# A change to a kernel

A Trainium2 kernel in Tile for eight cores. Each change is traced through the code before it is run; then its result is given, and at the end why.

## The inputs

From the reference program:

~~~python
D_MODEL = 2048
BATCH = 1
SEQ = 512
DEPTH = 1
DA_HEADS = 4
DA_QK_DIM = 64
DA_V_DIM = 128
Q_BLOCK = 128
HG_HEADS = 6
HG_K_DIM = 128
HG_V_DIM = 128
HG_CHUNK = 16
NSA_HEADS = 6
NSA_KV_HEADS = 2
NSA_GROUP = NSA_HEADS // NSA_KV_HEADS
NSA_DIM = 128
CMP_LEN = 32
CMP_STRIDE = 16
CMP_HIDDEN = 256
SLC_BLOCK = 64
SLC_TOPK = 16
SLC_Q_BLOCK = 64
WINDOW = 512
WIN_Q_BLOCK = 128
FORCE_BONUS = 1.0e4
D_A = DA_HEADS * DA_V_DIM
D_B = HG_HEADS * HG_V_DIM
D_C = NSA_HEADS * NSA_DIM
D_MIX = D_A + D_B + D_C
D_FF = ((8 * D_MODEL // 3 + 255) // 256) * 256
IN_SIZES = (
    DA_HEADS * 2 * DA_QK_DIM, DA_HEADS * 2 * DA_QK_DIM, D_A,
    HG_HEADS * HG_K_DIM, HG_HEADS * HG_K_DIM, D_B, D_B,
    D_C,
    NSA_KV_HEADS * NSA_DIM, NSA_KV_HEADS * NSA_DIM,
    NSA_KV_HEADS * NSA_DIM, NSA_KV_HEADS * NSA_DIM,
    NSA_KV_HEADS * NSA_DIM, NSA_KV_HEADS * NSA_DIM,
    NSA_HEADS * 3,
)
D_IN = sum(IN_SIZES)
kernel_name = "hymba_diffattn_hgrn2_nsa_trunk"
~~~

The reference program's inputs, by name, type and shape, before any split over the cores:

~~~text
x: bfloat16 [1, 512, 2048]
attn_norm: bfloat16 [1, 2048]
w_in: bfloat16 [1, 2048, 6930]
da_lam_q1: bfloat16 [1, 64]
da_lam_k1: bfloat16 [1, 64]
da_lam_q2: bfloat16 [1, 64]
da_lam_k2: bfloat16 [1, 64]
da_norm: bfloat16 [1, 4, 128]
hg_gamma: bfloat16 [1, 768]
hg_norm: bfloat16 [1, 6, 128]
nsa_pe_k: bfloat16 [1, 32, 128]
nsa_pe_v: bfloat16 [1, 32, 128]
nsa_ck_w1: bfloat16 [1, 4096, 256]
nsa_ck_w2: bfloat16 [1, 256, 128]
nsa_cv_w1: bfloat16 [1, 4096, 256]
nsa_cv_w2: bfloat16 [1, 256, 128]
w_out: bfloat16 [1, 2048, 2048]
ffn_norm: bfloat16 [1, 2048]
w_gate: bfloat16 [1, 2048, 5632]
w_up: bfloat16 [1, 2048, 5632]
w_down: bfloat16 [1, 5632, 2048]
final_norm: bfloat16 [2048]
~~~

## The kernel

This version passes the check below.

~~~python
import numpy as np
import ml_dtypes
from concourse import mybir
import concourse.bass as bass
ALU = mybir.AluOpType
ACT = mybir.ActivationFunctionType
AX = mybir.AxisListType
BF = mybir.dt.bfloat16
F32 = mybir.dt.float32
U8 = mybir.dt.uint8
RG = [list(range(8))]
ALL = ("core_a", "core_b", "hbm")
NEG = -1.0e30
EPS = 1e-6
def input_shard_spec():
    return {
        "nsa_pe_k": (None, ALL, None),
        "nsa_pe_v": (None, ALL, None),
        "nsa_ck_w1": (None, ALL, None),
        "nsa_cv_w1": (None, ALL, None),
        "w_out": (None, None, ALL),
        "ffn_norm": (None, ALL),
        "w_gate": (None, None, ALL),
        "w_up": (None, None, ALL),
        "w_down": (None, ALL, None),
    }
def _constants():
    i = np.arange(128)
    u, t = i[:, None], i[None, :]
    c = {}
    lev = []
    lmask = [(u == t)]
    for l in range(7):
        same = (u >> l) == (t >> l)
        right = ((t >> l) & 1) == 1
        lev.append(same & np.where(right, u <= t, u > t))
        lmask.append(((u >> (l + 1)) == (t >> (l + 1))) & (((u >> l) & 1) == 0) & right)
    incl, suff = (u <= t), (u > t)
    same_tok = (u % 16) == (t % 16)
    c["cb"] = np.concatenate(
        [np.eye(128), np.ones((128, 128))] + lev + [incl, suff, same_tok], axis=1
    ).astype(ml_dtypes.bfloat16)
    c["lm"] = np.stack(lmask, 1).reshape(128, 1024).astype(np.uint8)
    pm = np.zeros((8, 128, 512 + 64 + 64), np.float32)
    pf = np.zeros((8, 128, 8), np.float32)
    for core in range(8):
        p, br = core % 2, (core // 2) % 2
        for s, blk in enumerate((p, 3 - p)):
            q = blk * 128 + i
            k0 = 0 if s == 0 else 256
            keys = k0 + np.arange(256)
            pm[core, :, 256 * s:256 * s + 256] = np.where(keys[None, :] <= q[:, None], 0, NEG)
            ends = np.arange(32) * 16 + 31
            ok = ends[None, :] <= q[:, None]
            ok[:, 31] = False
            pm[core, :, 512 + 32 * s:544 + 32 * s] = np.where(ok, 0, NEG)
            pm[core, :, 576 + 32 * s:608 + 32 * s] = ok
            pf[core, :, s] = np.where(q < 511, 0.0, 1e30) if br else 1e30
            pf[core, :, 2 + s] = (511 - q) if br else 0
        pf[core, :, 4] = 1 - br
        pf[core, :, 5] = br
    c["pm"] = pm.astype(ml_dtypes.bfloat16)
    c["pf"] = pf
    return c
def kernel(tc, ins, outs):
    nc = tc.nc
    V, S, T, G = nc.vector, nc.scalar, nc.tensor, nc.gpsimd
    out = outs[0]
    C = _constants()
    d_cb = nc.inline_tensor(C["cb"], name="c_cb")
    d_lm = nc.inline_tensor(C["lm"], name="c_lm")
    d_pm = nc.inline_tensor(C["pm"], name="c_pm")
    d_pf = nc.inline_tensor(C["pf"], name="c_pf")
    pid = nc.sync.partition_id()
    pv = nc.vector.partition_id()
    par = nc.sync.snap(pid % 2)
    hh = nc.sync.snap(pid % 6)
    aa = nc.sync.snap(pid // 2)
    gg = nc.sync.snap(pid // 4)
    jb = nc.sync.snap((pid // 2) % 2)
    from contextlib import ExitStack
    es = ExitStack()
    with tc.block(schedule_with_timeline_sim=True), es:
        cp = es.enter_context(tc.sbuf_pool(name="const", bufs=1))
        wk = es.enter_context(tc.sbuf_pool(name="work", bufs=1))
        ld = nc.sync.dma_start
        def lda(out_, in_, after):
            first = out_[0:1]
            last = after[0:1]
            while len(first.shape) > 2:
                first = first[:, 0]
            while len(last.shape) > 2:
                last = last[:, 0]
            ld(out=first[:, 0:1], in_=last[:, 0:1])
            ld(out=out_, in_=in_)
        def gather(dst, src):
            with tc.collective(replica_groups=RG, shared_outs=[dst], sems=1) as cc:
                (recv,) = cc.sems
                inc = cc.remote_dma_broadcast_einops(dst, src, remote_sem=recv, repeat="R p f -> S p R f")
                cc.wait_inc(recv, inc, acquire=[dst])
        def gather2(*pairs):
            with tc.collective(replica_groups=RG, shared_outs=[d for d, _ in pairs], sems=len(pairs)) as cc:
                incs = [cc.remote_dma_broadcast_einops(d, sr, remote_sem=sem, repeat="R p f -> S p R f") for (d, sr), sem in zip(pairs, cc.sems)]
                for (d, _), sem, inc in zip(pairs, cc.sems, incs):
                    cc.wait_inc(sem, inc, acquire=[d])
        xb = wk.tile([128, 4, 2048], BF, name="xb", tag="X")
        cb = cp.tile([128, 128 * 12], BF, name="cb")
        ld(out=cb[:, 0:128], in_=d_cb[:, 0:128])
        gat = cp.tile([16, 128], BF, name="gat")
        ld(out=gat[:], in_=ins["attn_norm"][0].rearrange("(k p) -> k p", p=128))
        xv = ins["x"][0].rearrange("(b p) c -> p b c", p=128)
        for c0, c1 in ((0, 256), (256, 512), (512, 1024), (1024, 1536), (1536, 2048)):
            ld(out=xb[:, :, c0:c1], in_=xv[:, :, c0:c1])
        ident = cb[:, 0:128]
        ones = cb[:, 128:256]
        lev = cb[:, 256:256 + 896]
        incl = cb[:, 1152:1280]
        suff = cb[:, 1280:1408]
        samet = cb[:, 1408:1536]
        wi = ins["w_in"][0].rearrange("(k p) c -> p k c", p=128)
        wp = es.enter_context(tc.sbuf_pool(name="wp", bufs=1, side="right"))
        w_a = wp.tile([128, 16, 530], BF, name="w_a", tag="SA")
        w_c = wp.tile([128, 16, 512], BF, name="w_c", tag="SB")
        w_q = wp.tile([128, 16, 512], BF, name="w_q", tag="SC")
        w_v = wp.tile([128, 16, 256], BF, name="w_v", tag="SD")
        ld(out=w_a[:, :, 0:128], in_=wi[:, :, bass.ds(hh * 128 + 1536, 128)])
        ld(out=w_a[:, :, 128:146], in_=wi[:, :, 6912:6930])
        ld(out=w_a[:, :, 274:402], in_=wi[:, :, bass.ds(aa * 128 + par * 512 + 512, 128)])
        ld(out=w_a[:, :, 402:530], in_=wi[:, :, bass.ds(jb * 512 + gg * 128 + par * 256 + 5888, 128)])
        ld(out=w_a[:, :, 146:274], in_=wi[:, :, bass.ds(hh * 128 + 2304, 128)])
        ld(out=cb[:, 128:], in_=d_cb[:, 128:])
        w1 = cp.tile([128, 2, 4, 256], BF, name="w1")
        pe4 = cp.tile([4, 2, 128], BF, name="pe4")
        for n, (a, pe) in enumerate((("nsa_ck_w1", "nsa_pe_k"), ("nsa_cv_w1", "nsa_pe_v"))):
            ld(out=w1[:, n], in_=ins[a][0].rearrange("(l p) c -> p l c", p=128))
            ld(out=pe4[:, n], in_=ins[pe][0])
        pm = cp.tile([128, 640], BF, name="pm")
        ld(out=pm[:], in_=d_pm[bass.ds(pid, 1)].rearrange("o p c -> (o p) c"))
        pf = cp.tile([128, 8], F32, name="pf")
        ld(out=pf[:], in_=d_pf[bass.ds(pid, 1)].rearrange("o p c -> (o p) c"))
        lamv = cp.tile([128, 4, 64], BF, name="lamv")
        for n, a in enumerate(("da_lam_q1", "da_lam_k1", "da_lam_q2", "da_lam_k2")):
            ld(out=lamv[:, n, :], in_=ins[a][0:1, :].to_broadcast([128, 64]))
        dan = cp.tile([128, 1], BF, name="dan")
        ld(out=dan[:], in_=ins["da_norm"][0, bass.ds(aa, 1), :].rearrange("o p -> p o"))
        ld(out=w_c[:], in_=wi[:, :, 5376:5888])
        ld(out=w_q[:, :, 0:128], in_=wi[:, :, bass.ds(aa * 128, 128)])
        lda(w_q[:, :, 128:512], wi[:, :, bass.ds(gg * 384 + 4608, 384)], w_q[:, :, 0:128])
        lm = cp.tile([128, 8, 128], U8, name="lm")
        ld(out=lm[:], in_=d_lm[:, :].rearrange("p (l t) -> p l t", l=8))
        wgs, wus, wdr = ins["w_gate"][0], ins["w_up"][0], ins["w_down"][0]
        chain = []
        def ldc(out_, in_):
            lda(out_, in_, chain[-3])
            chain.append(out_)
        epsT = cp.tile([128, 1], F32, name="epsT")
        V.memset(epsT[:], EPS)
        mhalf = cp.tile([128, 4], F32, name="mhalf")
        G.memset(mhalf[:], -0.5)
        S.preload_act_table_set("natural_log_exp_and_others")
        onesf = cp.tile([128, 128], F32, name="onesf")
        V.memset(onesf[:], 1.0)
        identf = cp.tile([128, 128], F32, name="identf")
        V.tensor_copy(out=identf[:], in_=ident)
        sametf = cp.tile([128, 128], F32, name="sametf")
        V.tensor_copy(out=sametf[:], in_=samet)
        pp = es.enter_context(tc.psum_pool(name="pp", bufs=2))
        r = wk.tile([128, 4], F32, name="r")
        ssq = wk.tile([128, 4], F32, name="ssq")
        junk = wk.tile([128, 2048], BF, name="junk", tag="JC")
        junk2 = wk.tile([128, 2048], BF, name="junk2", tag="J")
        def rsqrt_mean(dst, src, n, rows=128):
            S.activation(out=dst, in_=src, func=ACT.Ln, bias=epsT[0:rows], scale=1.0 / n)
            S.activation(out=dst, in_=dst, func=ACT.Exp, scale=-0.5)
        hT = wk.tile([128, 16, 512], BF, name="hT", tag="hT")
        gatf = wk.tile([128, 16], F32, name="gatf")
        pga = pp.tile([128, 16], BF, name="pga", tag="tr", bufs=1)
        T.transpose(pga[:], gat[:], ident[0:16, 0:16])
        V.tensor_copy(out=gatf[:], in_=pga[:])
        for k in range(16):
            pt = pp.tile([128, 4, 128], BF, name="pt", tag="w", bufs=4)
            for b in range(4):
                T.transpose(pt[:, b, :], xb[:, b, 128 * k:128 * k + 128], ident)
            if k % 2 == 0:
                V.tensor_scalar(out=hT[:, k, :], in0=pt[:].rearrange("p b t -> p (b t)"), scalar1=gatf[:, k:k + 1], scalar2=None, op0=ALU.mult)
            else:
                S.activation(out=hT[:, k, :], in_=pt[:].rearrange("p b t -> p (b t)"), func=ACT.Copy, scale=gatf[:, k:k + 1])
        for b in range(4):
            if b % 2 == 0:
                S.activation(out=junk[:], in_=xb[:, b, :], func=ACT.Square, accum_out=ssq[:, b:b + 1])
            else:
                V.scalar_tensor_tensor(out=junk2[:], in0=xb[:, b, :], scalar=1.0, in1=xb[:, b, :], op0=ALU.mult, op1=ALU.mult, accum_out=ssq[:, b:b + 1])
        rsqrt_mean(r[:], ssq[:], 2048)
        f = wk.tile([128, 4, 128], F32, name="f", tag="f")
        gts = wk.tile([128, 4, 18], F32, name="gts")
        for b in range(4):
            ps = pp.tile([128, 146], F32, name="psf", tag="pj")
            for k in range(16):
                T.matmul(ps[:], lhsT=hT[:, k, 128 * b:128 * b + 128], rhs=w_a[:, k, 0:146], start=k == 0, stop=k == 15)
            V.tensor_scalar(out=f[:, b, :], in0=ps[:, 0:128], scalar1=r[:, b:b + 1], scalar2=None, op0=ALU.mult)
            S.activation(out=gts[:, b, :], in_=ps[:, 128:146], func=ACT.Copy, scale=r[:, b:b + 1])
        prb = pp.tile([128, 512], F32, name="prb", tag="pj")
        for b in range(4):
            dg = wk.tile([128, 128], F32, name="dg", tag="dg", bufs=2)
            V.tensor_scalar(out=dg[:], in0=identf[:], scalar1=r[:, b:b + 1], scalar2=None, op0=ALU.mult)
            T.matmul(prb[:, 128 * b:128 * b + 128], lhsT=onesf[:], rhs=dg[:], start=True, stop=True)
        rbc = wk.tile([128, 512], F32, name="rbc")
        S.copy(out=rbc[:], in_=prb[:])
        ysend = cp.tile([128, 768], BF, name="ysend")
        ysn = cp.tile([128, 768], BF, name="ysn")
        fa = wk.tile([128, 4, 128], F32, name="fa", tag="fa")
        fl = wk.tile([128, 4, 128], F32, name="fl", tag="fl")
        lf = wk.tile([128, 4, 128], F32, name="lf", tag="lf")
        lhi = wk.tile([128, 4, 128], BF, name="lhi", tag="lhi")
        llo = wk.tile([128, 4, 128], BF, name="llo", tag="llo")
        key = wk.tile([128, 4, 128], BF, name="key", tag="key")
        V.scalar_tensor_tensor(out=fa[:], in0=f[:], scalar=-1.0, in1=f[:], op0=ALU.mult, op1=ALU.max)
        S.activation(out=fl[:], in_=fa[:], func=ACT.Exp, scale=-1.0)
        S.activation(out=fl[:], in_=fl[:], func=ACT.Ln, bias=1.0)
        V.scalar_tensor_tensor(out=lf[:], in0=f[:], scalar=0.0, in1=fl[:], op0=ALU.min, op1=ALU.subtract)
        V.tensor_copy(out=lhi[:], in_=lf[:])
        V.tensor_tensor(out=llo[:], in0=lf[:], in1=lhi[:], op=ALU.subtract)
        V.tensor_tensor(out=fa[:], in0=lf[:], in1=f[:], op=ALU.subtract)
        S.activation(out=key[:], in_=fa[:], func=ACT.Exp)
        qhg = wk.tile([128, 512], BF, name="qhg")
        qda = wk.tile([128, 2, 256], BF, name="qda")
        qns = wk.tile([128, 3, 256], BF, name="qns")
        G.memset(qda[:], 0.0)
        def proj_d(dst, wt, col, quse):
            n = 256 if quse else 512
            ps = pp.tile([128, n], F32, name="psd", tag="pj")
            src = hTq if quse else hT
            for k in range(16):
                T.matmul(ps[:], lhsT=wt[:, k, col:col + 128], rhs=src[:, k, :], start=k == 0, stop=k == 15)
            V.tensor_tensor(out=dst, in0=ps[:], in1=(rbq if quse else rbc)[:], op=ALU.mult)
        xs = wk.tile([128, 2, 512], BF, name="xs", tag="xs")
        xr = wk.tile([128, 2, 8, 512], BF, name="xr", tag="X")
        for n in range(2):
            proj_d(xs[:, n], w_a, 274 + 128 * n, False)
        gather2((xr[:, 0], xs[:, 0]), (xr[:, 1], xs[:, 1]))
        proj_d(qhg[:], w_a, 146, False)
        kT = wk.tile([128, 512], BF, name="kT")
        pk = pp.tile([128, 4, 128], BF, name="pk", tag="tr", bufs=1)
        for b in range(4):
            T.transpose(pk[:, b, :], key[:, b, :], ident)
        S.copy(out=kT[:], in_=pk[:].rearrange("p b t -> p (b t)"))
        lda(w_v[:, :, 0:128], wi[:, :, bass.ds(hh * 128 + 3072, 128)], w_q[:, :, 0:128])
        w2 = cp.tile([128, 2, 2, 128], BF, name="w2")
        for n, a in enumerate(("nsa_ck_w2", "nsa_cv_w2")):
            ld(out=w2[:, n], in_=ins[a][0].rearrange("(l p) c -> p l c", p=128))
        lda(w_v[:, :, 128:256], wi[:, :, bass.ds(hh * 128 + 3840, 128)], w_q[:, :, 0:128])
        hgn = cp.tile([128, 1], BF, name="hgn")
        ld(out=hgn[:], in_=ins["hg_norm"][0, bass.ds(hh, 1), :].rearrange("o p -> p o"))
        wo = cp.tile([128, 16, 256], BF, name="wo", tag="wo")
        lda(wo[:], ins["w_out"][0].rearrange("(k p) c -> p k c", p=128), w_v[:, :, 0:128])
        pq = pv % 2
        hTq = wk.tile([128, 16, 256], BF, name="hTq", tag="hTq")
        rbq = wk.tile([128, 256], F32, name="rbq", tag="rbq")
        hTc = wk.tile([128, 16, 32, 4], BF, name="hTc", tag="JC")
        rbcc = wk.tile([128, 32, 4], F32, name="rbcc")
        cof = (pv % 4) * 4
        V.tensor_copy(out=hTc[:], in_=hT[:].rearrange("p k (m i) -> p k m i", i=16)[:, :, :, bass.ds(cof, 4)])
        V.tensor_copy(out=rbcc[:], in_=rbc[:].rearrange("p (m i) -> p m i", i=16)[:, :, bass.ds(cof, 4)])
        for s, blk in enumerate((pq, 3 - pq)):
            V.tensor_copy(out=hTq[:, :, 128 * s:128 * s + 128], in_=hT[:, :, bass.ds(blk * 128, 128)])
            V.tensor_copy(out=rbq[:, 128 * s:128 * s + 128], in_=rbc[:, bass.ds(blk * 128, 128)])
        gq = wk.tile([128, 2, 9], F32, name="gq")
        gv4 = gts[:].rearrange("p b (g c) -> p b g c", g=2)
        for s, blk in enumerate((pq, 3 - pq)):
            V.tensor_copy(out=gq[:, s:s + 1, :], in_=gv4[:, bass.ds(blk, 1), bass.ds(pv // 4, 1), :].rearrange("p b g c -> p (b g) c"))
        peT = cp.tile([128, 2, 4], BF, name="peT")
        ppe = pp.tile([128, 2, 4], BF, name="ppe", tag="tr", bufs=1)
        for n in range(2):
            T.transpose(ppe[:, n], pe4[:, n], ident[0:4, 0:4])
        V.tensor_copy(out=peT[:], in_=ppe[:])
        selc = wk.tile([128, 2, 2, 32, 4], BF, name="selc")
        for n in range(2):
            for g in range(2):
                ps = pp.tile([128, 32, 4], F32, name="psc", tag="pj")
                for k in range(16):
                    T.matmul(ps[:].rearrange("p m i -> p (m i)"), lhsT=w_c[:, k, 256 * n + 128 * g:256 * n + 128 * g + 128], rhs=hTc[:, k].rearrange("p m i -> p (m i)"), start=k == 0, stop=k == 15)
                tmp = wk.tile([128, 32, 4], F32, name="tmpc", tag="tmpc", bufs=2)
                V.tensor_tensor(out=tmp[:], in0=ps[:], in1=rbcc[:], op=ALU.mult)
                V.tensor_tensor(out=selc[:, n, g], in0=tmp[:], in1=peT[:, n:n + 1, :].to_broadcast([128, 32, 4]), op=ALU.add)
        hidp = wk.tile([128, 2, 2, 64], BF, name="hidp")
        for n in range(2):
            ps = pp.tile([128, 2, 64], F32, name="psh", tag="pj")
            for h2 in range(2):
                for i in range(4):
                    T.matmul(ps[:, h2, :].rearrange("p (g m) -> p g m", g=2), lhsT=w1[:, n, i, 128 * h2:128 * h2 + 128], rhs=selc[:, n, :, :, i], start=i == 0, stop=i == 3)
            V.tensor_copy(out=hidp[:, n], in_=ps[:])
        hidr = wk.tile([128, 8, 256], BF, name="hidr", tag="J")
        gather(hidr[:], hidp[:].rearrange("p a b c -> p (a b c)"))
        E = wk.tile([128, 9, 512], BF, name="E", tag="E")
        for b in range(4):
            for half in range(2):
                ps = pp.tile([128, 4, 128], F32, name="pse", tag="w", bufs=4)
                for n, lx in enumerate((lhi, llo)):
                    if half == 0:
                        T.matmul(ps[:].rearrange("p l t -> p (l t)"), lhsT=lx[:, b, :], rhs=lev[:, 0:512], start=n == 0, stop=n == 1)
                    else:
                        T.matmul(ps[:, 0:3].rearrange("p l t -> p (l t)"), lhsT=lx[:, b, :], rhs=lev[:, 512:896], start=n == 0, stop=n == 1)
                for n, lx in enumerate((lhi, llo)):
                    if half == 1:
                        T.matmul(ps[:, 3], lhsT=lx[:, b, :], rhs=incl if b % 2 else suff, start=n == 0, stop=n == 1)
                S.activation(out=E[:, 4 * half:4 * half + 4, 128 * b:128 * b + 128], in_=ps[:], func=ACT.Exp)
        ps9 = pp.tile([128, 4, 128], F32, name="ps9", tag="w", bufs=4)
        for b in range(4):
            terms = [(b, incl if b >= 2 else suff)]
            if b == 3:
                terms.append((2, ones))
            if b == 0:
                terms.append((1, ones))
            seq = [(lx, bb, m) for (bb, m) in terms for lx in (lhi, llo)]
            for n, (lx, bb, m) in enumerate(seq):
                T.matmul(ps9[:, b], lhsT=lx[:, bb, :], rhs=m, start=n == 0, stop=n == len(seq) - 1)
        S.activation(out=E[:, 8, :], in_=ps9[:].rearrange("p b t -> p (b t)"), func=ACT.Exp)
        ps = pp.tile([128, 256], F32, name="psd", tag="pj")
        for k in range(16):
            T.matmul(ps[:], lhsT=w_q[:, k, 0:128], rhs=hTq[:, k, :], start=k == 0, stop=k == 15)
        for c in range(2):
            sl = slice(64 * c, 64 * c + 64)
            V.tensor_tensor(out=qda[sl, c], in0=ps[sl], in1=rbq[sl], op=ALU.mult)
        kx = wk.tile([128, 2, 512], BF, name="kx")
        vx = wk.tile([128, 512], BF, name="vx", tag="vx")
        tv = wk.tile([128, 2, 4, 128], BF, name="tv")
        pe2 = (pv // 2) * 2
        def take_kv(n):
            V.tensor_copy(out=kx[:, n:n + 1], in_=xr[:, n, bass.ds(pe2, 1), :])
            V.tensor_copy(out=vx[:].unsqueeze(1), in_=xr[:, n, bass.ds(pe2 + 1, 1), :])
            pk = pp.tile([128, 4, 128], BF, name="pkv", tag="tr", bufs=1)
            for b in range(4):
                T.transpose(pk[:, b], vx[:, 128 * b:128 * b + 128], ident)
            S.copy(out=tv[:, n], in_=pk[:])
        def attend(qT, n, scale, win):
            kTt = kx[:, n]
            sa = pp.tile([128, 256], F32, name="sa", tag="w", bufs=4)
            sb = pp.tile([128, 512], F32, name="sb", tag="w", bufs=4)
            T.matmul(sa[:], lhsT=qT[:, 0:128], rhs=kTt[:, 0:256], start=True, stop=False)
            T.matmul(sa[:], lhsT=ident, rhs=pm[:, 0:256], start=False, stop=True)
            T.matmul(sb[:, 0:256], lhsT=qT[:, 128:256], rhs=kTt[:, 0:256], start=True, stop=True)
            T.matmul(sb[:, 256:512], lhsT=qT[:, 128:256], rhs=kTt[:, 256:512], start=True, stop=False)
            T.matmul(sb[:, 256:512], lhsT=ident, rhs=pm[:, 256:512], start=False, stop=True)
            nm = wk.tile([128, 2], F32, name="nm", tag="nm", bufs=3)
            V.tensor_reduce(out=nm[:, 0:1], in_=sa[:], axis=AX.X, op=ALU.max, negate=True)
            V.tensor_reduce(out=nm[:, 1:2], in_=sb[:], axis=AX.X, op=ALU.max, negate=True)
            if win:
                V.scalar_tensor_tensor(out=nm[:], in0=nm[:], scalar=scale, in1=pf[:, 0:2], op0=ALU.mult, op1=ALU.min)
            else:
                V.tensor_scalar(out=nm[:], in0=nm[:], scalar1=scale, scalar2=None, op0=ALU.mult)
            P = wk.tile([128, 768], BF, name="P", tag="P", bufs=2)
            rs = wk.tile([128, 2], F32, name="rs", tag="rs", bufs=3)
            S.activation(out=P[:, 0:256], in_=sa[:], func=ACT.Exp, scale=scale, bias=nm[:, 0:1], accum_out=rs[:, 0:1])
            S.activation(out=P[:, 256:768], in_=sb[:], func=ACT.Exp, scale=scale, bias=nm[:, 1:2], accum_out=rs[:, 1:2])
            ptp = pp.tile([128, 6, 128], BF, name="ptp", tag="w", bufs=4)
            for c in range(6):
                T.transpose(ptp[:, c], P[:, 128 * c:128 * c + 128], ident)
            pT = wk.tile([128, 6, 128], BF, name="pT", tag="pT", bufs=2)
            (S.copy if win else V.tensor_copy)(out=pT[:], in_=ptp[:])
            o = pp.tile([128, 2, 128], F32, name="o", tag="o", bufs=1)
            for c in range(2):
                T.matmul(o[:, 0], lhsT=pT[:, c], rhs=tv[:, n, c], start=c == 0, stop=c == 1)
            for c in range(4):
                T.matmul(o[:, 1], lhsT=pT[:, 2 + c], rhs=tv[:, n, c], start=c == 0, stop=c == 3)
            return o, rs, nm
        lp = wk.tile([128, 2, 64], F32, name="lp")
        lv4 = lamv[:].rearrange("p (a two) d -> p a two d", two=2)
        V.tensor_tensor(out=lp[:], in0=lv4[:, :, 0], in1=lv4[:, :, 1], op=ALU.mult)
        ls = wk.tile([128, 2], F32, name="ls")
        V.tensor_reduce(out=ls[:], in_=lp[:], axis=AX.X, op=ALU.add)
        S.activation(out=ls[:], in_=ls[:], func=ACT.Exp)
        nlam = wk.tile([128, 1], F32, name="nlam")
        V.tensor_tensor(out=nlam[:], in0=ls[:, 1:2], in1=ls[:, 0:1], op=ALU.subtract)
        V.tensor_scalar(out=nlam[:], in0=nlam[:], scalar1=-0.2, scalar2=None, op0=ALU.add)
        dang = wk.tile([128, 1], F32, name="dang")
        V.tensor_scalar(out=dang[:], in0=dan[:], scalar1=0.8, scalar2=None, op0=ALU.mult)
        ol = wk.tile([128, 2, 2], F32, name="ol")
        od = wk.tile([128, 2, 128], F32, name="od")
        dss = wk.tile([128, 2], F32, name="dss")
        ya = wk.tile([128, 2, 128], BF, name="ya")
        take_kv(0)
        take_kv(1)
        o0, rs0, _ = attend(qda[:, 0], 0, 0.125, False)
        V.reciprocal(out=ol[:, 0], in_=rs0[:])
        for s in range(2):
            V.tensor_scalar(out=od[:, s], in0=o0[:, s], scalar1=ol[:, 0, s:s + 1], scalar2=None, op0=ALU.mult)
        pg = pp.tile([128, 8, 31], F32, name="pg", tag="tr", bufs=1)
        hv = hidr[:].rearrange("p r (x m) -> p r x m", m=32)
        for rr in range(8):
            of = 0 if rr < 4 else 1
            T.matmul(pg[:], lhsT=ident, rhs=hv[:, rr, :, of:of + 31], start=rr == 0, stop=rr == 7)
        hx = wk.tile([128, 4, 31], F32, name="hx")
        V.tensor_copy(out=hx[:], in_=pg[:].rearrange("p (x g) m -> p x g m", g=2)[:, :, bass.ds(pv // 4, 1), :].rearrange("p x g m -> p (x g) m"))
        h3 = wk.tile([128, 4, 31], F32, name="h3")
        V.tensor_tensor(out=h3[:], in0=hx[:], in1=hx[:], op=ALU.mult)
        V.tensor_scalar(out=h3[:], in0=h3[:], scalar1=0.044715, scalar2=1.0, op0=ALU.mult, op1=ALU.add)
        V.tensor_tensor(out=h3[:], in0=h3[:], in1=hx[:], op=ALU.mult)
        V.tensor_scalar(out=h3[:], in0=h3[:], scalar1=-25.0, scalar2=None, op0=ALU.max)
        S.activation(out=h3[:], in_=h3[:], func=ACT.Exp, scale=-2.0 * 0.7978845608028654)
        S.activation(out=h3[:], in_=h3[:], func=ACT.Ln, bias=1.0)
        S.activation(out=h3[:], in_=h3[:], func=ACT.Exp, scale=-1.0)
        gl = wk.tile([128, 4, 31], BF, name="gl")
        V.tensor_tensor(out=gl[:], in0=hx[:], in1=h3[:], op=ALU.mult)
        pkc = pp.tile([128, 32], F32, name="pkc", tag="tr", bufs=1)
        for h2 in range(2):
            T.matmul(pkc[:, 0:31], lhsT=w2[:, 0, h2], rhs=gl[:, h2], start=h2 == 0, stop=h2 == 1)
        kcT = wk.tile([128, 31], BF, name="kcT")
        V.tensor_copy(out=kcT[:], in_=pkc[:, 0:31])
        pvc = pp.tile([31, 128], F32, name="pvc", tag="tr", bufs=1)
        for h2 in range(2):
            T.matmul(pvc[:], lhsT=gl[:, 2 + h2], rhs=w2[:, 1, h2], start=h2 == 0, stop=h2 == 1)
        vc = wk.tile([31, 128], BF, name="vc")
        V.tensor_copy(out=vc[:], in_=pvc[:])
        for j in range(3):
            proj_d(qns[:, j, :], w_q, 128 + 128 * j, True)
        xres = cp.tile([128, 4, 256], BF, name="xres")
        ld(out=xres[:], in_=ins["x"][0].rearrange("(b p) c -> p b c", p=128)[:, :, bass.ds(pid * 256, 256)])
        gff = cp.tile([128, 2], BF, name="gff")
        ld(out=gff[:], in_=ins["ffn_norm"][0].rearrange("(k p) -> p k", p=128))
        gu0, gu1 = [None] * 16, [None] * 16
        def ld_gu(dst, lst, hf, k0, n):
            for m, a in enumerate((wgs, wus)):
                ldc(dst[:, :, m], a.rearrange("(k p) c -> p k c", p=128)[:, k0:k0 + n, 352 * hf:352 * hf + 352])
            for k in range(n):
                lst[k0 + k] = dst[:, k]
        chain.extend((w_v[:, :, 0:128], w_v[:, :, 128:256], wo[:]))
        wg0 = wp.tile([128, 11, 2, 352], BF, name="wg0", tag="SA")
        ld_gu(wg0[:, 0:6], gu0, 0, 0, 6)
        ld_gu(wg0[:, 6:11], gu0, 0, 6, 5)
        wg1 = wp.tile([128, 11, 2, 352], BF, name="wg1", tag="SB")
        ld_gu(wg1[:, 0:5], gu0, 0, 11, 5)
        ld_gu(wg1[:, 5:11], gu1, 1, 0, 6)
        for l in range(9):
            hs = 1 << l
            for side, src in ((0, kT), (1, qhg)):
                ev = E[:, l, :].rearrange("p (n two h) -> p n two h", two=2, h=hs)[:, :, side, :]
                sv = src[:].rearrange("p (n two h) -> p n two h", two=2, h=hs)[:, :, side, :]
                G.tensor_tensor(out=ev, in0=ev, in1=sv, op=ALU.mult)
        AT = wk.tile([128, 4, 128], BF, name="AT", tag="lhi")
        def level(l):
            ps = pp.tile([128, 4, 128], F32, name="psl", tag="w", bufs=4)
            for b in range(4):
                sl = slice(128 * b, 128 * b + 128)
                if l == 0:
                    T.matmul(ps[:, b], lhsT=kT[:, sl], rhs=qhg[:, sl], start=True, stop=True)
                else:
                    T.matmul(ps[:, b], lhsT=E[:, l - 1, sl], rhs=E[:, l - 1, sl], start=True, stop=True)
            if l == 0:
                V.tensor_tensor(out=AT[:], in0=ps[:], in1=lm[:, 0:1, :].to_broadcast([128, 4, 128]), op=ALU.mult)
            else:
                V.copy_predicated(out=AT[:], mask=lm[:, l:l + 1, :].to_broadcast([128, 4, 128]), data=ps[:])
        scl = 128.0 ** -0.5
        gsg = wk.tile([128, 2, 9], F32, name="gsg")
        V.tensor_scalar(out=gsg[:], in0=gq[:], scalar1=-80.0, scalar2=None, op0=ALU.max)
        S.activation(out=gsg[:], in_=gsg[:], func=ACT.Exp, scale=-1.0)
        V.tensor_scalar(out=gsg[:], in0=gsg[:], scalar1=1.0, scalar2=None, op0=ALU.add)
        V.reciprocal(out=gsg[:], in_=gsg[:])
        g3 = gsg[:].rearrange("p s (j c) -> p s j c", c=3)
        gb = wk.tile([128, 2, 3], F32, name="gb")
        V.tensor_scalar(out=gb[:], in0=g3[:, :, :, 1], scalar1=pf[:, 4:5], scalar2=None, op0=ALU.mult)
        V.scalar_tensor_tensor(out=gb[:], in0=g3[:, :, :, 2], scalar=pf[:, 5:6], in1=gb[:], op0=ALU.mult, op1=ALU.add)
        psc = pp.tile([128, 2, 3, 32], F32, name="pscc", tag="tr", bufs=1)
        for s in range(2):
            for j in range(3):
                T.matmul(psc[:, s, j, 0:31], lhsT=qns[:, j, 128 * s:128 * s + 128], rhs=kcT[:], start=True, stop=False)
                T.matmul(psc[:, s, j, 0:31], lhsT=ident, rhs=pm[:, 512 + 32 * s:543 + 32 * s], start=False, stop=True)
        cm = wk.tile([128, 2, 3, 1], F32, name="cm")
        V.tensor_reduce(out=cm[:].rearrange("p s j o -> p s (j o)"), in_=psc[:, :, :, 0:31], axis=AX.X, op=ALU.max)
        ce = wk.tile([128, 2, 3, 32], F32, name="ce")
        V.memset(ce[:], 0.0)
        for s in range(2):
            V.tensor_tensor(out=ce[:, s, :, 0:31], in0=psc[:, s, :, 0:31], in1=cm[:, s].to_broadcast([128, 3, 31]), op=ALU.subtract)
        S.activation(out=ce[:], in_=ce[:], func=ACT.Exp, scale=scl)
        for s in range(2):
            V.tensor_tensor(out=ce[:, s], in0=ce[:, s], in1=pm[:, 576 + 32 * s:608 + 32 * s].unsqueeze(1).to_broadcast([128, 3, 32]), op=ALU.mult)
        cs = wk.tile([128, 2, 3, 1], F32, name="cs")
        V.tensor_reduce(out=cs[:].rearrange("p s j o -> p s (j o)"), in_=ce[:], axis=AX.X, op=ALU.add)
        V.tensor_scalar(out=cs[:], in0=cs[:], scalar1=1e-30, scalar2=None, op0=ALU.max)
        V.reciprocal(out=cs[:], in_=cs[:])
        V.scalar_tensor_tensor(out=cs[:].rearrange("p s j o -> p s (j o)"), in0=g3[:, :, :, 0], scalar=0.5, in1=cs[:].rearrange("p s j o -> p s (j o)"), op0=ALU.mult, op1=ALU.mult)
        cpb = wk.tile([128, 2, 3, 32], BF, name="cpb")
        for s in range(2):
            V.tensor_tensor(out=cpb[:, s], in0=ce[:, s], in1=cs[:, s].to_broadcast([128, 3, 32]), op=ALU.mult)
        pct = pp.tile([32, 6, 128], BF, name="pct", tag="tr", bufs=1)
        for s in range(2):
            for j in range(3):
                T.transpose(pct[:, 3 * s + j], cpb[:, s, j], ident)
        cpT = wk.tile([32, 6, 128], BF, name="cpT")
        S.copy(out=cpT[:], in_=pct[:])
        yc = wk.tile([128, 3, 2, 128], F32, name="yc")
        for s in range(2):
            pco = pp.tile([128, 3, 128], F32, name="pco", tag="tr", bufs=1)
            for j in range(3):
                T.matmul(pco[:, j], lhsT=cpT[0:31, 3 * s + j], rhs=vc[:], start=True, stop=True)
            S.copy(out=yc[:, :, s], in_=pco[:])
        o1, rs1, _ = attend(qda[:, 1], 0, 0.125, False)
        V.reciprocal(out=ol[:, 1], in_=rs1[:])
        V.tensor_scalar(out=ol[:, 1], in0=ol[:, 1], scalar1=nlam[:], scalar2=None, op0=ALU.mult)
        dsq = wk.tile([128, 2, 128], F32, name="dsq")
        for s in range(2):
            V.scalar_tensor_tensor(out=od[:, s], in0=o1[:, s], scalar=ol[:, 1, s:s + 1], in1=od[:, s], op0=ALU.mult, op1=ALU.add)
            S.activation(out=dsq[:, s], in_=od[:, s], func=ACT.Square, accum_out=dss[:, s:s + 1])
        rsqrt_mean(dss[:], dss[:], 128)
        for s in range(2):
            S.activation(out=ya[:, s], in_=od[:, s], func=ACT.Copy, scale=dss[:, s:s + 1])
        pk = pp.tile([128, 2, 128], BF, name="pk3", tag="o", bufs=1)
        for s in range(2):
            T.transpose(pk[:, s], ya[:, s], ident)
        S.activation(out=ysend[:, 512:768], in_=pk[:].rearrange("p b t -> p (b t)"), func=ACT.Copy, scale=dang[:])
        yda = wk.tile([128, 8, 256], BF, name="yda", tag="JC")
        gather(yda[:], ysend[:, 512:768])
        ycb = wk.tile([128, 3, 2, 128], BF, name="ycb", tag="ycb")
        yn = wk.tile([128, 3, 8, 256], BF, name="yn", tag="X")
        ys = wk.tile([128, 3, 2, 2, 256], BF, name="ys", tag="ys")
        def nsa_head(j):
            o, rs, nm = attend(qns[:, j, :], 1, scl, True)
            ex = wk.tile([128, 2], F32, name="ex", tag="ex", bufs=2)
            S.activation(out=ex[:], in_=nm[:], func=ACT.Exp)
            V.tensor_tensor(out=ex[:], in0=ex[:], in1=pf[:, 2:4], op=ALU.mult)
            V.tensor_tensor(out=ex[:], in0=ex[:], in1=rs[:], op=ALU.add)
            V.reciprocal(out=ex[:], in_=ex[:])
            V.tensor_tensor(out=ex[:], in0=ex[:], in1=gb[:, :, j], op=ALU.mult)
            for s in range(2):
                V.scalar_tensor_tensor(out=ycb[:, j, s], in0=o[:, s], scalar=ex[:, s:s + 1], in1=yc[:, j, s], op0=ALU.mult, op1=ALU.add)
            pk = pp.tile([128, 2, 128], BF, name="pk4", tag="tr", bufs=1)
            for s in range(2):
                T.transpose(pk[:, s], ycb[:, j, s], ident)
            S.copy(out=ysn[:, 256 * j:256 * j + 256], in_=pk[:].rearrange("p b t -> p (b t)"))
            if j == 1:
                gather2(*((yn[:, i], ysn[:, 256 * i:256 * i + 256]) for i in range(2)))
                sum_branches(0)
                sum_branches(1)
        def sum_branches(j):
            for g in range(2):
                V.tensor_tensor(out=ys[:, j, g], in0=yn[:, j, 4 * g:4 * g + 2], in1=yn[:, j, 4 * g + 2:4 * g + 4], op=ALU.add)
        nsa_head(0)
        for l in range(4):
            level(l)
        nsa_head(1)
        for l in range(4, 8):
            level(l)
        AO = wk.tile([128, 6, 128], BF, name="AO", tag="AO")
        po = pp.tile([128, 2, 128], F32, name="po1", tag="w", bufs=4)
        T.matmul(po[:, 0], lhsT=E[:, 7, 0:128], rhs=E[:, 7, 128:256], start=True, stop=True)
        T.matmul(po[:, 1], lhsT=E[:, 7, 256:384], rhs=E[:, 7, 384:512], start=True, stop=True)
        S.copy(out=AO[:, 0:2], in_=po[:])
        po = pp.tile([128, 4, 128], F32, name="po2", tag="w", bufs=4)
        for s in range(2):
            T.matmul(po[:, 2 * s:2 * s + 2].rearrange("p a t -> p (a t)"), lhsT=E[:, 8, 128 * s:128 * s + 128], rhs=E[:, 8, 256:512], start=True, stop=True)
        S.copy(out=AO[:, 2:6], in_=po[:])
        tvh = wk.tile([128, 4, 128], BF, name="tvh", tag="xs")
        gf = [wk.tile([128, 2, 128], F32, name="gf%d" % n, tag=("rbcf", "lfh")[n]) for n in range(2)]
        sgt = [wk.tile([128, 2, 128], F32, name="sgt%d" % n, tag=("flh", "fah")[n]) for n in range(2)]
        for b in range(4):
            ps = pp.tile([128, 256], F32, name="pst", tag="pj")
            for k in range(16):
                T.matmul(ps[:], lhsT=hT[:, k, 128 * b:128 * b + 128], rhs=w_v[:, k, :], start=k == 0, stop=k == 15)
            S.activation(out=tvh[:, b], in_=ps[:, 0:128], func=ACT.Copy, scale=r[:, b:b + 1])
            V.tensor_scalar(out=gf[b // 2][:, b % 2], in0=ps[:, 128:256], scalar1=r[:, b:b + 1], scalar2=-40.0, op0=ALU.mult, op1=ALU.max)
            if b % 2:
                sg = sgt[b // 2]
                S.activation(out=sg[:], in_=gf[b // 2][:], func=ACT.Exp, scale=-1.0)
                S.activation(out=sg[:], in_=sg[:], func=ACT.Ln, bias=1.0)
                S.activation(out=sg[:], in_=sg[:], func=ACT.Exp, scale=-1.0)
                V.tensor_tensor(out=sg[:], in0=sg[:], in1=gf[b // 2][:], op=ALU.mult)
        pairs = {0: [(0, AT[:, 0])], 1: [(0, AO[:, 0]), (1, AT[:, 1])],
                 2: [(0, AO[:, 2]), (1, AO[:, 4]), (2, AT[:, 2])],
                 3: [(0, AO[:, 3]), (1, AO[:, 5]), (2, AO[:, 1]), (3, AT[:, 3])]}
        poh = pp.tile([128, 4, 128], F32, name="poh", tag="w", bufs=4)
        for b in range(4):
            for n, (s, a) in enumerate(pairs[b]):
                T.matmul(poh[:, b], lhsT=a, rhs=tvh[:, s, 0:128], start=n == 0, stop=n == b)
        hgnf = wk.tile([128, 1], F32, name="hgnf")
        V.tensor_copy(out=hgnf[:], in_=hgn[:])
        for hb in range(2):
            hss = wk.tile([128, 2], F32, name="hss%d" % hb)
            yb = wk.tile([128, 2, 128], BF, name="yb%d" % hb, tag=("key", "llo")[hb])
            for n in range(2):
                osq = wk.tile([128, 128], F32, name="osq", tag="osq", bufs=2)
                S.activation(out=osq[:], in_=poh[:, 2 * hb + n], func=ACT.Square, accum_out=hss[:, n:n + 1])
            rsqrt_mean(hss[:], hss[:], 128)
            pk = pp.tile([128, 2, 128], BF, name="pk2", tag="tr", bufs=1)
            for n in range(2):
                V.scalar_tensor_tensor(out=yb[:, n], in0=poh[:, 2 * hb + n], scalar=hss[:, n:n + 1], in1=sgt[hb][:, n], op0=ALU.mult, op1=ALU.mult)
                T.transpose(pk[:, n, :], yb[:, n, :], ident)
            S.activation(out=ysend[:, 256 * hb:256 * hb + 256], in_=pk[:].rearrange("p b t -> p (b t)"), func=ACT.Copy, scale=hgnf[:])
        yhg = wk.tile([128, 2, 8, 256], BF, name="yhg", tag="E")
        gather2((yhg[:, 0], ysend[:, 0:256]), (yhg[:, 1], ysend[:, 256:512]))
        nsa_head(2)
        gather(yn[:, 2], ysn[:, 512:768])
        sum_branches(2)
        fin = cp.tile([128, 256], BF, name="fin")
        for c in range(8):
            ld(out=fin[16 * c:16 * c + 16, :], in_=ins["final_norm"][256 * c:256 * c + 256].unsqueeze(0).to_broadcast([16, 256]))
        slot = [(0, 0), (1, 0), (1, 1), (0, 1)]
        xp = wk.tile([128, 4, 256], F32, name="xp", tag="rsum")
        def nsa_terms(b, j):
            p, s = slot[b]
            return [(ys[:, j, g, p, 128 * s:128 * s + 128], 10 + 3 * g + j) for g in range(2)]
        for b2 in range(2):
            pso = pp.tile([128, 2, 256], F32, name="pso", tag="pj")
            for b in (2 * b2, 2 * b2 + 1):
                p, s = slot[b]
                mm = [(yda[:, 2 * a + p, 128 * s:128 * s + 128], a) for a in range(4)] + nsa_terms(b, 0) + nsa_terms(b, 1)
                for n, (l, kk) in enumerate(mm):
                    T.matmul(pso[:, b % 2], lhsT=l, rhs=wo[:, kk, :], start=n == 0, stop=n == 7)
            V.tensor_tensor(out=xp[:, 2 * b2:2 * b2 + 2], in0=pso[:], in1=xres[:, 2 * b2:2 * b2 + 2], op=ALU.add)
        x2 = wk.tile([128, 4, 256], BF, name="x2", tag="f")
        ss2 = wk.tile([128, 4], F32, name="ss2")
        hgs = wk.tile([128, 4, 2, 128], BF, name="hgs", tag="fa")
        gfff = wk.tile([128, 2], F32, name="gfff")
        G.tensor_copy(out=gfff[:], in_=gff[:])
        hgr = wk.tile([128, 4, 8, 256], BF, name="hgr", tag="X")
        ssr = wk.tile([128, 4, 8, 1], F32, name="ssr")
        r2 = wk.tile([128, 4], F32, name="r2")
        jk = wk.tile([128, 256], BF, name="jk")
        def rsqrt_pool(dst, src, n, w):
            V.tensor_scalar(out=dst, in0=src, scalar1=1.0 / n, scalar2=EPS, op0=ALU.mult, op1=ALU.add)
            G.tensor_tensor(out=dst, in0=dst, in1=mhalf[:, 0:w], op=ALU.pow)
        for b in range(4):
            pso = pp.tile([128, 256], F32, name="pso2", tag="pj")
            mm = [(yhg[:, b // 2, h, 128 * (b % 2):128 * (b % 2) + 128], 4 + h) for h in range(6)] + nsa_terms(b, 2)
            for n, (l, kk) in enumerate(mm):
                T.matmul(pso[:], lhsT=l, rhs=wo[:, kk, :], start=n == 0, stop=n == 7)
            V.tensor_tensor(out=x2[:, b], in0=pso[:], in1=xp[:, b], op=ALU.add)
            if b == 0:
                S.activation(out=jk[:, 0:1], in_=x2[:, 0, 0:1], func=ACT.Silu)
            S.activation(out=jk[:], in_=x2[:, b], func=ACT.Square, accum_out=ss2[:, b:b + 1])
            pk = pp.tile([128, 2, 128], BF, name="pk5", tag="tr", bufs=1)
            for j in range(2):
                T.transpose(pk[:, j], x2[:, b, 128 * j:128 * j + 128], ident)
            for j in range(2):
                V.tensor_scalar(out=hgs[:, b, j], in0=pk[:, j], scalar1=gfff[:, j:j + 1], scalar2=None, op0=ALU.mult)
            gather2((hgr[:, b], hgs[:, b].rearrange("p j t -> p (j t)")), (ssr[:, b], ss2[:, b:b + 1]))
            V.tensor_reduce(out=r2[:, b:b + 1], in_=ssr[:, b].rearrange("p r b -> p b r"), axis=AX.X, op=ALU.add)
            rsqrt_pool(r2[:, b:b + 1], r2[:, b:b + 1], 2048, 1)
        chain.extend([hgr[:, 0, 0]] * 3)
        wg2 = wp.tile([128, 10, 2, 352], BF, name="wg2", tag="SC")
        ld_gu(wg2[:, 0:5], gu1, 1, 6, 5)
        ld_gu(wg2[:, 5:10], gu1, 1, 11, 5)
        wdq = wk.tile([128, 2, 2048], BF, name="wdq", tag="hTq")
        ldc(wdq[:, 0], wdr[0:128])
        ldc(wdq[:, 1], wdr[128:256])
        wdv = wp.tile([128, 2, 2048], BF, name="wdv", tag="SD")
        ldc(wdv[:, 0], wdr[256:384])
        ldc(wdv[:, 1], wdr[384:512])
        wdh = wk.tile([128, 2, 2048], BF, name="wdh", tag="hT")
        ldc(wdh[:, 0], wdr[512:640])
        G.memset(wdh[64:128, 1], 0.0)
        ldc(wdh[0:64, 1], wdr[640:704])
        wdn = [wdq[:, 0], wdq[:, 1], wdv[:, 0], wdv[:, 1], wdh[:, 0], wdh[:, 1]]
        hgv = hgr[:].rearrange("p h r (j t) -> p h (r j) t", j=2)
        part = wk.tile([128, 2, 2048], BF, name="part", tag="E")
        rvt = cp.tile([128, 2, 2048], BF, name="rvt", tag="wo")
        fog = [wk.tile([128, 2048], BF, name="fog%d" % n, tag=("JC", "J")[n]) for n in range(2)]
        def finish_block(b):
            rv = rvt[:, b % 2]
            if b < 3:
                ps = wk.tile([128, 1024], F32, name="rsum", tag="rsum")
                V.tensor_tensor(out=ps[:], in0=rv[:, 0:1024], in1=rv[:, 1024:2048], op=ALU.add)
                V.tensor_tensor(out=ps[:, 0:512], in0=ps[:, 0:512], in1=ps[:, 512:1024], op=ALU.add)
                V.tensor_tensor(out=ps[:, 0:256], in0=ps[:, 0:256], in1=ps[:, 256:512], op=ALU.add)
            else:
                ps = pp.tile([128, 256], F32, name="psr", tag="o", bufs=1)
                for rr in range(8):
                    T.matmul(ps[:], lhsT=ident, rhs=rv[:, 256 * rr:256 * rr + 256], start=rr == 0, stop=rr == 7)
            fsq = wk.tile([128, 1], F32, name="fsq", tag="fsq", bufs=2)
            S.activation(out=jk[:], in_=ps[:, 0:256], func=ACT.Square, accum_out=fsq[:])
            tot = wk.tile([128, 256], F32, name="tot", tag="rbq")
            V.tensor_tensor(out=tot[:], in0=ps[:, 0:256], in1=fin[:], op=ALU.mult)
            pr = pp.tile([128, 1], F32, name="pr", tag="tr", bufs=1)
            T.matmul(pr[:], lhsT=sametf[:], rhs=fsq[:], start=True, stop=True)
            fr = wk.tile([128, 1], F32, name="fr", tag="fr", bufs=2)
            rsqrt_pool(fr[:], pr[:], 2048, 1)
            fo = wk.tile([128, 256], BF, name="fo", tag="fo", bufs=2)
            V.tensor_scalar(out=fo[:], in0=tot[:], scalar1=fr[:], scalar2=None, op0=ALU.mult)
            fg = fog[b % 2]
            with tc.collective(replica_groups=RG, shared_outs=[fg[:]], sems=1) as cc:
                (recv,) = cc.sems
                inc = cc.remote_dma_broadcast_einops(fg[:].rearrange("p (c f) -> p c f", c=8), fo[:], remote_sem=recv, repeat="R (c p) f -> S (R p) c f", sizes={"c": 8, "p": 16})
                cc.wait_inc(recv, inc, acquire=[fg[:]])
            nc.sync.dma_start(out=out[0, 128 * b:128 * b + 128, :], in_=fg[:])
        act4 = wk.tile([128, 4, 704], BF, name="act4", tag="ys")
        def gate_up(b, hf):
            gu = (gu0, gu1)[hf]
            act = act4[:, b]
            pgt = pp.tile([128, 352], F32, name="pgt", tag="w", bufs=4)
            pup = pp.tile([128, 352], F32, name="pup", tag="w", bufs=4)
            for n, ps in enumerate((pgt, pup)):
                for k in range(16):
                    T.matmul(ps[:], lhsT=hgv[:, b, k], rhs=gu[k][:, n], start=k == 0, stop=k == 15)
            sg = wk.tile([128, 352], F32, name="sg", tag=("fl", "lf")[(b + hf) % 2])
            S.activation(out=sg[:], in_=pgt[:], func=ACT.Silu, scale=r2[:, b:b + 1])
            V.scalar_tensor_tensor(out=act[:, 352 * hf:352 * hf + 352], in0=pup[:], scalar=r2[:, b:b + 1], in1=sg[:], op0=ALU.mult, op1=ALU.mult)
        for b in range(4):
            gate_up(b, 0)
        aTs = []
        def act_t(b):
            act = act4[:, b]
            aT = wk.tile([128, 6, 128], BF, name="aT", tag="pT", bufs=2)
            pk = pp.tile([128, 6, 128], BF, name="pk6", tag="tr", bufs=1)
            for k in range(5):
                T.transpose(pk[:, k], act[:, 128 * k:128 * k + 128], ident)
            T.transpose(pk[0:64, 5], act[:, 640:704], ident)
            V.tensor_copy(out=aT[:, 0:5], in_=pk[:, 0:5])
            V.tensor_copy(out=aT[0:64, 5], in_=pk[0:64, 5])
            G.memset(aT[64:128, 5], 0.0)
            aTs.append(aT)
        def down(b):
            aT = aTs[b]
            pa = part[:, b % 2]
            for c in range(4):
                ps = pp.tile([128, 512], F32, name="psdn", tag="pj")
                for k in range(6):
                    T.matmul(ps[:], lhsT=aT[:, k], rhs=wdn[k][:, 512 * c:512 * c + 512], start=k == 0, stop=k == 5)
                if c % 2 == 0:
                    V.tensor_copy(out=pa[:, 512 * c:512 * c + 512], in_=ps[:])
                else:
                    S.copy(out=pa[:, 512 * c:512 * c + 512], in_=ps[:])
            V.tensor_tensor(out=pa[:, bass.ds(pv * 256, 256)], in0=pa[:, bass.ds(pv * 256, 256)], in1=x2[:, b], op=ALU.add)
            with tc.collective(replica_groups=RG, shared_outs=[rvt[:, b % 2]], sems=1) as cc:
                (recv,) = cc.sems
                inc = cc.remote_dma_broadcast_einops(rvt[:, b % 2].rearrange("p (r f) -> p r f", r=8), pa.rearrange("p (c f) -> p c f", c=8), remote_sem=recv, rearrange="R (S p) c f -> S (c p) R f")
                cc.wait_inc(recv, inc, acquire=[rvt[:, b % 2]])
        gate_up(0, 1)
        act_t(0)
        gate_up(1, 1)
        act_t(1)
        down(0)
        gate_up(2, 1)
        act_t(2)
        down(1)
        finish_block(0)
        gate_up(3, 1)
        act_t(3)
        down(2)
        finish_block(1)
        down(3)
        finish_block(2)
        finish_block(3)
~~~

## The check

Each version is built for the chip and then run in the instruction-level simulator with its race detector on. The run must end, and the outputs must be finite and agree with the reference within bounds. A version can fail by a data race, a semaphore race, a deadlock, NaN or inf, wrong values, a read of memory that it has not written, or a refusal by the build. The simulator fills memory that was never written with NaN and refuses most reads of bytes that still belong to an earlier tile. Tile gives a tile its slot at its first write; tiles of one tag take their slots in the order in which the code first writes them, while other ready work may be reordered; a deadlock over slots is found when the kernel is built. The race detector takes semaphore waits and drains, with what follows from them, as order. Queue order serves between TensorE's matmuls and transposes, except in the row-tile case below; on another engine it does not order a compute instruction's write after an earlier compute instruction's read, whatever the distance. It also counts as data races, when nothing orders them, two engines on one PSUM bank and 32-partition quadrant, reads included; two matmuls from different row tiles of one tiling mode into one bank and quadrant; and two Pool instructions in which different Q7 cores both read or both write the same 16 partitions, the cores being counted from each operand's start partition. A wait on an engine's compute instruction covers its earlier compute instructions. Most reads of SBUF or PSUM bytes last written under another tensor's name are refused, padding included.

## Change 1, to the kernel above

~~~diff
--- before.py
+++ after.py
@@ -129,7 +129,7 @@
         ld(out=w_a[:, :, 402:530], in_=wi[:, :, bass.ds(jb * 512 + gg * 128 + par * 256 + 5888, 128)])
         ld(out=w_a[:, :, 146:274], in_=wi[:, :, bass.ds(hh * 128 + 2304, 128)])
         ld(out=cb[:, 128:], in_=d_cb[:, 128:])
-        w1 = cp.tile([128, 2, 4, 256], BF, name="w1")
+        w1 = cp.tile([128, 2, 4, 256], BF, name="w1", tag="w1")
         pe4 = cp.tile([4, 2, 128], BF, name="pe4")
         for n, (a, pe) in enumerate((("nsa_ck_w1", "nsa_pe_k"), ("nsa_cv_w1", "nsa_pe_v"))):
             ld(out=w1[:, n], in_=ins[a][0].rearrange("(l p) c -> p l c", p=128))
@@ -661,14 +661,14 @@
                 V.tensor_tensor(out=ps[:, 0:512], in0=ps[:, 0:512], in1=ps[:, 512:1024], op=ALU.add)
                 V.tensor_tensor(out=ps[:, 0:256], in0=ps[:, 0:256], in1=ps[:, 256:512], op=ALU.add)
             else:
-                ps = pp.tile([128, 256], F32, name="psr", tag="o", bufs=1)
+                ps = pp.tile([128, 256], F32, name="psr", tag="w", bufs=4)
                 for rr in range(8):
                     T.matmul(ps[:], lhsT=ident, rhs=rv[:, 256 * rr:256 * rr + 256], start=rr == 0, stop=rr == 7)
             fsq = wk.tile([128, 1], F32, name="fsq", tag="fsq", bufs=2)
             S.activation(out=jk[:], in_=ps[:, 0:256], func=ACT.Square, accum_out=fsq[:])
             tot = wk.tile([128, 256], F32, name="tot", tag="rbq")
             V.tensor_tensor(out=tot[:], in0=ps[:, 0:256], in1=fin[:], op=ALU.mult)
-            pr = pp.tile([128, 1], F32, name="pr", tag="tr", bufs=1)
+            pr = pp.tile([128, 1], F32, name="pr", tag="o", bufs=1)
             T.matmul(pr[:], lhsT=sametf[:], rhs=fsq[:], start=True, stop=True)
             fr = wk.tile([128, 1], F32, name="fr", tag="fr", bufs=2)
             rsqrt_pool(fr[:], pr[:], 2048, 1)
@@ -695,6 +695,8 @@
         for b in range(4):
             gate_up(b, 0)
         aTs = []
+        x2pad = cp.tile([128, 2048], BF, name="x2pad", tag="w1")
+        G.memset(x2pad[:], 0.0)
         def act_t(b):
             act = act4[:, b]
             aT = wk.tile([128, 6, 128], BF, name="aT", tag="pT", bufs=2)
@@ -709,15 +711,12 @@
         def down(b):
             aT = aTs[b]
             pa = part[:, b % 2]
-            for c in range(4):
-                ps = pp.tile([128, 512], F32, name="psdn", tag="pj")
+            V.tensor_copy(out=x2pad[:, bass.ds(pv * 256, 256)], in_=x2[:, b])
+            for c0, cn in ((0, 512), (512, 512), (1024, 512)) + (((1536, 512),) if b < 3 else ((1536, 256), (1792, 256))):
+                ps = pp.tile([128, cn], F32, name="psdn", tag="pj")
                 for k in range(6):
-                    T.matmul(ps[:], lhsT=aT[:, k], rhs=wdn[k][:, 512 * c:512 * c + 512], start=k == 0, stop=k == 5)
-                if c % 2 == 0:
-                    V.tensor_copy(out=pa[:, 512 * c:512 * c + 512], in_=ps[:])
-                else:
-                    S.copy(out=pa[:, 512 * c:512 * c + 512], in_=ps[:])
-            V.tensor_tensor(out=pa[:, bass.ds(pv * 256, 256)], in0=pa[:, bass.ds(pv * 256, 256)], in1=x2[:, b], op=ALU.add)
+                    T.matmul(ps[:], lhsT=aT[:, k], rhs=wdn[k][:, c0:c0 + cn], start=k == 0, stop=k == 5)
+                V.tensor_tensor(out=pa[:, c0:c0 + cn], in0=ps[:], in1=x2pad[:, c0:c0 + cn], op=ALU.add)
             with tc.collective(replica_groups=RG, shared_outs=[rvt[:, b % 2]], sems=1) as cc:
                 (recv,) = cc.sems
                 inc = cc.remote_dma_broadcast_einops(rvt[:, b % 2].rearrange("p (r f) -> p r f", r=8), pa.rearrange("p (c f) -> p c f", c=8), remote_sem=recv, rearrange="R (S p) c f -> S (c p) R f")
@@ -732,9 +731,9 @@
         down(1)
         finish_block(0)
         gate_up(3, 1)
+        finish_block(1)
         act_t(3)
         down(2)
-        finish_block(1)
         down(3)
         finish_block(2)
         finish_block(3)
~~~

### Trace

1. The diff, hunk by hunk.
 - `w1` gets the explicit tag `"w1"` in pool `const` (bufs=1).
 - `psr` (block 3 only) moves from PSUM tag `o` to `w`; `pr` moves from `tr` to `o`.
 - New tile `x2pad` [128, 2048] bf16 in tag `w1`, zeroed once by `G.memset`.
 - `down` writes `x2[:, b]` into `x2pad` at the core's own 256 columns, then evacuates each `psdn` by one VectorE add. The last range is split in two for b=3. The ScalarE copies and the in-place add on `pa` go.
 - `finish_block(1)` moves ahead of `act_t(3)` and `down(2)`.

2. Space and slot of tag `w1`. `w1` takes 2·4·256·2 = 4096 bytes per partition, and `x2pad` takes 2048·2 = 4096, so the pool does not grow. `w1` is read by `lhsT=w1[:, n, i, 128 * h2:128 * h2 + 128]` in the `hidp` loop and nowhere else. `x2pad` takes the slot at its memset, behind the release of `w1`, which hangs on those 16 matmuls. None of them needs anything from the feed-forward part, so the slot has no cycle.

3. Can bytes of `w1` be read under the new name? `G.memset(x2pad[:], 0.0)` covers all 2048 columns of all 128 partitions before any `down`. The later write touches columns 256·pid to 256·pid+255, at most 1792 to 2047 for core 7. Every byte read has been written as `x2pad`.

4. PSUM banks. Tags are `w` 4, `pj` 2, `tr` 1 and `o` 1, together 8, unchanged. `psr` is 256·4 = 1024 bytes, within one `w` bank. `pr` is 4 bytes in the `o` bank. A `psdn` of 512 columns fills 2048 bytes, and one of 256 takes 1024.

5. Could the tag moves make a slot cycle? The last users of `o` before `pr` are the `attend` outputs, ending with `nsa_head(2)`, read by `V.scalar_tensor_tensor(out=ycb...)`. After that come pr(0) to pr(3), each released once `rsqrt_pool` has read it. `psr` follows the last `pgt`/`pup` pair, from `gate_up(3, 1)`, whose readers are the Silu and the VectorE multiply. None of those waits for block 3. `tr` now holds only `pk6` at the end, so `act_t(3)` no longer queues behind a `pr`.

6. Do two engines meet on one bank? In the `o` bank, pr is written by TensorE and then read by VectorE, a true dependency; the next pr waits for the release. In the `w` bank, `psr` is read by ScalarE (Square) and VectorE (times `fin`). Both are readers of one bank × quadrant, and the Trainium skill's PSUM page counts such reads as a collision too. The old `psr` in `o` had the same two readers, and the tracker that serialises same-bank accesses of two engines works per tensor, whichever tag holds it. `psdn` now has only VectorE as reader.

7. The column loop by hand. The conditional sits inside its own parentheses, so b=0 gives (0,512), (512,512), (1024,512), (1536,512). b=3 gives the first three, then (1536,256), (1792,256), ending at 2048. Each covers `pa` completely and once. Each range runs k=0..5 with `start=k == 0, stop=k == 5`, and `wdn[k][:, c0:c0 + cn]` matches `cn`. The last contraction tile uses `aT[:, 5]`, whose rows 64 to 127 are zeroed, as are those of `wdh[:, 1]`.

8. Operand legality. The add has one fp32 PSUM input, one bf16 SBUF input and a bf16 SBUF output. The Trainium skill allows a VectorE instruction one tensor input from PSUM, and this is one. The dynamic offset `pv` is VectorE's own register and the new copy runs on VectorE. GpSimd touches only SBUF in its memset.

9. Values. Before: round the product to bf16, add `x2` in the owned columns, round again. Now: ps + x2 with one rounding; elsewhere ps + 0. For b=1, does anything of block 0 remain in `x2pad`? The copy overwrites the same 256 columns each time, as `pv` is fixed, and the other 1792 stay zero. The sum matches, slightly more exactly.

10. Ordering on `x2pad`. Block 0: memset (Pool), copy (VectorE), four adds reading. Block 1: the copy must follow block 0's adds, a write after earlier reads on one engine. Queue order does not count there, and the Trainium skill says the DRAIN is no visibility fence. Is that edge tracked? The tile is one object in the access history, write-after-read and read-after-write are both recorded, and the waits are generated. The register-held offset overlaps the static ranges read; the old add put the same kind of access between static writes and the send from `pa`, and needed the same overlap.

11. The new Pool memset beside its neighbours. It starts at partition 0, while `G.memset(aT[64:128, 5], 0.0)` starts at 64, so different Q7 cores write partitions 64 to 127. Is that pair ordered? No dataflow joins them, since they write different tiles. The kernel already holds such pairs: `G.memset(wdh[64:128, 1], 0.0)` beside the full-width pow of `rsqrt_pool`, and the aT(2) memset beside the pow of `finish_block(0)`, with no dataflow between. How the builder orders them is not printed, so this closes only weakly, as the one residual doubt.

12. The moved `finish_block(1)`. It reads `rvt[:, 1]` from down(1) and still precedes down(3), the next writer of that half. down(2) writes half 0, after `finish_block(0)`. Collectives run down0, down1, fin0, fin1, down2, down3, fin2, fin3, alike on every core. pr(1) needs peers' down(1), which precedes their fin1, so no core waits on a later send.

13. Other slots across the move. aT(3) needs the slot of aT(1), freed by down(1). `rsum`, `rbq`, `fsq`, `fr`, `fo` and `fog[1]` keep their order 0, 1, 2, 3. `pa` for b=2 reuses half 0 behind down(0)'s send, a tracked read of `part`; only VectorE writes it now, which removes a cross-engine join.

14. Weighing. No certain fault was found. The riskiest new access is the repeated dynamic write of `x2pad` behind the previous block's adds, closed by the tracked write-after-read on that tile. The Pool memset neighbours are the smaller doubt. The forecast is a pass.

Verdict before the run: it passes the check (chance of passing: 87 in 100).

### Result

The version passed the check.

## Why change 1 passed

A near version was refused by the build:

~~~text
ValueError: Not enough space for pool "wp" with 56.5625 kb per partition, max_allocated=0 in MemoryType.SB. There was 53.40625 kb per partition left
Pool allocated at kernel.py:121
~~~

From that version to this one:

~~~diff
--- before.py
+++ after.py
@@ -130,5 +130,5 @@
         ld(out=w_a[:, :, 146:274], in_=wi[:, :, bass.ds(hh * 128 + 2304, 128)])
         ld(out=cb[:, 128:], in_=d_cb[:, 128:])
-        w1 = cp.tile([128, 2, 4, 256], BF, name="w1")
+        w1 = cp.tile([128, 2, 4, 256], BF, name="w1", tag="w1")
         pe4 = cp.tile([4, 2, 128], BF, name="pe4")
         for n, (a, pe) in enumerate((("nsa_ck_w1", "nsa_pe_k"), ("nsa_cv_w1", "nsa_pe_v"))):
@@ -696,5 +696,5 @@
             gate_up(b, 0)
         aTs = []
-        x2pad = wk.tile([128, 2048], BF, name="x2pad")
+        x2pad = cp.tile([128, 2048], BF, name="x2pad", tag="w1")
         G.memset(x2pad[:], 0.0)
         def act_t(b):
~~~

The place where it could most easily have broken is SBUF space. `x2pad` is [128, 2048] bf16, 4096 bytes per partition.

In the near version it was `wk.tile([128, 2048], BF, name="x2pad")`, whose default tag gave it bytes of its own. The message says that `wp` needs 56.5625 kb with 53.40625 left, a shortfall of 3.15625 kb. The four tags of `wp` add up to that need: 16960 + 16384 + 16384 + 8192 = 57920 bytes. Taking back the 4 kb of `x2pad` turns the shortfall into 0.84375 kb spare.

This version declares `x2pad` in `cp` with `tag="w1"`, and `w1` carries the same tag. `w1` is 2·4·256·2 = 4096 bytes, so with `bufs=1` both share one slot and nothing grows. That tiles of one tag share slots of the largest tile's size is the tool's documented rule; the limit itself is in the message.

Sharing is safe because the last reads of `w1` are the 16 `hidp` matmuls, which need nothing from the feed-forward part. `x2pad` takes the slot at `G.memset(x2pad[:], 0.0)`, which writes every column under the new name before `down` reads any.

The trace in hindsight. The forecast was right. Step 2 decided it: equal sizes of 4096 bytes in one tag, no growth, and no slot cycle behind the 16 matmuls. Step 3 closes the reads under the new name.

Step 13 is false where it says that the tags "keep their order 0, 1, 2, 3": `rsum` serves only blocks 0, 1 and 2 there (`if b < 3`), and `fog[1]` only blocks 1 and 3. Their relative order is still kept.

Step 11 stayed open, since the builder's ordering of Pool neighbours is not printed. The pass settles it for the simulator's detector; a chip was not run. It likewise settles the tracked overlap that step 10 assumed for the register-held offset.

To carry over. When a change adds an SBUF tile to a kernel that nearly fills the memory, check whether its tag gives it new bytes or an existing slot. If it shares one, check that the earlier tile's last reader cannot depend on the new tile and that every byte read later has been written under the new name before that read.
